# A change to a kernel

A Trainium2 kernel in Tile. Each change is traced through the code before it is run; then its result is given, and at the end why.

## The inputs

From the reference program:

~~~python
D_MODEL = 1024
BATCH = 1
SEQ = 1024
DEPTH = 1
D_MIX = D_MODEL
EPS = 1e-6
NEG = -1e30
FORCE = 1e6
F_FLOOR = 1e-30
NSA_HEADS = 8
NSA_KV_GROUPS = 2
NSA_HD = 64
CMP_LEN = 32
CMP_STRIDE = 16
CMP_HID = 256
SEL_BLOCK = 64
SEL_TOPK = 16
SEL_QBLOCK = 32
WINDOW = 512
WIN_QBLOCK = 128
HG_HEADS = 4
HG_DK = 128
HG_DV = 128
HG_CHUNK = 64
D_FF = 2752
NSA_WIDTH = NSA_HEADS * NSA_HD
HG_WIDTH = HG_HEADS * HG_DV
KV_W = NSA_KV_GROUPS * NSA_HD
IN_SIZES = (NSA_WIDTH, KV_W, KV_W, KV_W, KV_W, KV_W, KV_W, NSA_HEADS * 3,
            HG_HEADS * HG_DK, HG_HEADS * HG_DK, HG_WIDTH, HG_WIDTH)
IN_COLS = sum(IN_SIZES)
IN_SPLITS = tuple(int(v) for v in np.cumsum(IN_SIZES)[:-1])
kernel_name = "hymba_nsa_hgrn2_macaron_alibi"
_drawn_inputs = setup_inputs
def setup_inputs(seed: int = 0) -> dict:
    key = jax.random.key(seed)
    ks = jax.random.split(key, 20)
    nrm = lambda k, shape, s: jax.random.normal(k, shape, jnp.float32) * s
    gain = lambda k, shape: 1.0 + 0.02 * jax.random.normal(k, shape, jnp.float32)
    L = DEPTH
    return {
        "x": jax.random.normal(ks[0], (BATCH, SEQ, D_MODEL), jnp.float32),
        "ffn1_norm": gain(ks[1], (L, D_MODEL)),
        "ffn1_w_gu": nrm(ks[2], (L, D_MODEL, 2 * D_FF), D_MODEL ** -0.5),
        "ffn1_w_down": nrm(ks[3], (L, D_FF, D_MODEL), D_FF ** -0.5),
        "mix_norm": gain(ks[4], (L, D_MODEL)),
        "w_in": nrm(ks[5], (L, D_MODEL, IN_COLS), D_MODEL ** -0.5),
        "cmp_pos_k": nrm(ks[6], (L, CMP_LEN, NSA_HD), 0.02),
        "cmp_pos_v": nrm(ks[7], (L, CMP_LEN, NSA_HD), 0.02),
        "cmp_k_w1": nrm(ks[8], (L, CMP_LEN * NSA_HD, CMP_HID), (CMP_LEN * NSA_HD) ** -0.5),
        "cmp_k_w2": nrm(ks[9], (L, CMP_HID, NSA_HD), CMP_HID ** -0.5),
        "cmp_v_w1": nrm(ks[10], (L, CMP_LEN * NSA_HD, CMP_HID), (CMP_LEN * NSA_HD) ** -0.5),
        "cmp_v_w2": nrm(ks[11], (L, CMP_HID, NSA_HD), CMP_HID ** -0.5),
        "hgrn_lower_bound": nrm(ks[12], (L, HG_HEADS * HG_DK), 0.1),
        "hgrn_out_norm": gain(ks[13], (L, HG_DV)),
        "w_out": nrm(ks[14], (L, D_MIX, D_MODEL), D_MIX ** -0.5),
        "ffn2_norm": gain(ks[15], (L, D_MODEL)),
        "ffn2_w_gu": nrm(ks[16], (L, D_MODEL, 2 * D_FF), D_MODEL ** -0.5),
        "ffn2_w_down": nrm(ks[17], (L, D_FF, D_MODEL), D_FF ** -0.5),
        "final_norm": gain(ks[18], (D_MODEL,)),
    }
def setup_inputs(seed=0):
    import zlib
    import numpy as np
    out = dict(_drawn_inputs(seed))
    spreads = {}
    factors = {'ffn1_norm': 5.719,
     'mix_norm': 4.62,
     'cmp_pos_k': 200.0,
     'cmp_pos_v': 200.0,
     'hgrn_out_norm': 19.886,
     'ffn2_norm': 21.707,
     'final_norm': 24.589}
    for name, (base, spread) in spreads.items():
        noise = np.random.default_rng([zlib.crc32(name.encode()), seed]).standard_normal(out[name].shape)
        drawn = base * np.exp(spread * noise) if base else spread * noise
        out[name] = __import__('jax').numpy.asarray(drawn.astype(out[name].dtype))
    for name, factor in factors.items():
        out[name] = (out[name] * factor).astype(out[name].dtype)
    return out
~~~

## The kernel

This version passes the check below. Parts that the changes do not touch are left out, as marked.

~~~python
import math
from contextlib import ExitStack
import numpy as np
import concourse.bass as bass
import concourse.tile as tile
from concourse import mybir
F32 = mybir.dt.float32
F32R = mybir.dt.float32r
I32 = mybir.dt.int32
U8 = mybir.dt.uint8
BF = mybir.dt.bfloat16
AF = mybir.ActivationFunctionType
OP = mybir.AluOpType
PSUM = bass.MemoryType.PSUM
DRAM = bass.MemoryType.DRAM
S, D, FF = 1024, 1024, 2752
NT = S // 128
KT = D // 128
EPS = 1e-6
MAGIC = float(0x5F3759DF)
def gu_cols(j):
    n = min(128, FF - j * 128)
# ... lines 23 to 29 stand in the diff
TILED = {"ffn1_w_gu": GU, "w_in": WIN, "w_out": WOUT, "ffn2_w_gu": GU}
def offsets(spec):
    at, o = {}, 0
    for k, cols in spec.items():
        n = sum(b - a for a, b in cols)
        at[k] = o, n
        o += n * D
    return at
def tiled(w, spec):
    out = []
    for cols in spec.values():
        t = np.concatenate([w[:, a:b] for a, b in cols], axis=1)
        out.append(t.reshape(KT, 128, -1).transpose(1, 0, 2).reshape(-1))
    return np.concatenate(out)
def layout(inputs):
# ... lines 45 to 48 left out
    a["gt"] = np.concatenate([a[k][0].reshape(KT, 128).T for k in ("ffn1_norm", "mix_norm", "ffn2_norm")], axis=1)
# ... lines 50 to 52 left out
class Net:
# ... lines 54 to 57 left out
    def wsrc(self, name, key):
        o, n = self.off[name][key]
        return self.i[name][o:o + n * D].rearrange("(p k c) -> p k c", p=128, k=KT)
    def nm(self, s):
        self.n += 1
        return f"{s}_{self.n}"
    def consts(self, ctx):
        tc, nc = self.tc, self.nc
        c = self.cp = ctx.enter_context(tc.tile_pool(name="const", bufs=1))
# ... lines 67 to 73 left out
        self.gb = self.cp.tile([128, D], F32, name=self.nm("gb"), tag="gb")
        self.nc.sync.dma_start(out=self.gb[:], in_=ap.to_broadcast([128, D]))
    def load_gains_t(self):
        self.gt = self.cp.tile([128, 3 * KT], F32, name="gt")
        self.nc.scalar.dma_start(out=self.gt[:], in_=self.i["gt"])
    def banks(self, ctx, **tags):
        self.ps = ctx.enter_context(self.tc.tile_pool(name=self.nm("ps"), bufs=1, space=PSUM, reuse_waits="tile"))
        self.tags = tags
    def bank(self, tag="a"):
        return self.ps.tile([128, 512], F32, name=self.nm("b"), tag=tag, bufs=self.tags[tag])
    def split(self, hi, lo, src, hi_eng="pool", lo_eng="dve"):
        nc = self.nc
        if hi_eng == "pool":
            nc.gpsimd.tensor_scalar(out=hi, in0=src, scalar1=1.0, scalar2=1.0, op0=OP.mult, op1=OP.mult)
        else:
            nc.scalar.activation(out=hi, in_=src, func=AF.Copy)
        eng = nc.gpsimd if lo_eng == "pool" else nc.vector
        eng.tensor_tensor(out=lo, in0=src, in1=hi.bitcast(F32), op=OP.subtract)
    def mm3(self, ps, wh, wl, xh, xl, first, last):
        mm = self.nc.tensor.matmul
        mm(ps, wh, xh, start=first, stop=False)
        mm(ps, wh, xl, start=False, stop=False)
        mm(ps, wl, xh, start=False, stop=last)
    def rsqrt(self, pool, ss, n, count, tag, more=None):
# ... lines 98 to 100 left out
        if more is None:
            nc.vector.tensor_scalar(out=v, in0=ss, scalar1=1.0 / count, scalar2=EPS, op0=OP.mult, op1=OP.add)
        else:
            nc.vector.scalar_tensor_tensor(out=v, in0=ss, scalar=EPS, in1=more, op0=OP.add, op1=OP.add)
        nc.vector.tensor_scalar(out=y.bitcast(I32), in0=v.bitcast(I32), scalar1=-0.5, scalar2=MAGIC,
                                op0=OP.mult, op1=OP.add)
        nc.vector.tensor_scalar(out=u, in0=v, scalar1=-0.5, scalar2=None, op0=OP.mult)
        for _ in range(3):
            if n == 1:
                nc.vector.scalar_tensor_tensor(out=a, in0=y, scalar=y, in1=u, op0=OP.mult, op1=OP.mult)
            else:
                nc.vector.tensor_tensor(out=a, in0=y, in1=y, op=OP.mult)
                nc.vector.tensor_tensor(out=a, in0=a, in1=u, op=OP.mult)
            nc.vector.scalar_tensor_tensor(out=y, in0=a, scalar=1.5, in1=y, op0=OP.add, op1=OP.mult)
# ... lines 115 to 117 left out
    def norm_rows(self, pool, h, half):
# ... lines 119 to 126 left out
        for i in range(4):
            xn = pool.tile([128, D], F32, name=self.nm("xn"), tag="xn", bufs=4)
            if i % 2:
                nc.gpsimd.tensor_scalar(out=xn[:], in0=h[half * 4 + i][:], scalar1=r[i], scalar2=1.0, op0=OP.mult, op1=OP.mult)
            else:
                nc.vector.tensor_scalar(xn[:], h[half * 4 + i][:], r[i], None, op0=OP.mult)
            xs.append(xn)
        return xs
    def norm_cols(self, xs, xh, xl, half, tag, gi):
        nc = self.nc
        for kt in range(KT):
            b = self.bank(tag)
            for i in range(4):
                nc.tensor.transpose(b[:, i * 128:(i + 1) * 128], xs[i][:, kt * 128:(kt + 1) * 128], self.ident[:])
            g = self.gt[:, gi * KT + kt:gi * KT + kt + 1]
            hi = xh[kt // 2][half][:, kt % 2, :]
            nc.scalar.activation(out=hi, in_=b[:], func=AF.Copy, scale=g)
            nc.vector.scalar_tensor_tensor(out=xl[kt // 2][half][:, kt % 2, :], in0=b[:], scalar=g,
                                           in1=hi.bitcast(F32), op0=OP.mult, op1=OP.subtract)
    def normR(self, pool, h, half, ones, R, hr):
# ... lines 147 to 152 left out
        b = self.bank("b") if half else self.b0
        dg = pool.tile([128, 4, 128], F32, name=self.nm("dg"), tag="jk", bufs=1)
        nc.vector.tensor_tensor(out=dg[:], in0=self.ident[:, None, :].to_broadcast([128, 4, 128]),
                                in1=y[:, :, None].to_broadcast([128, 4, 128]), op=OP.mult)
# ... lines 157 to 159 left out
    def splitT(self, raw, X, kt, half, gi):
        nc = self.nc
        kp, e = kt // 2, kt % 2
        nc.sync.dma_start(out=raw[:, e, :], in_=self.i["xt"][kt * 128:kt * 128 + 128, half * 512:half * 512 + 512])
        g = self.gt[:, gi * KT + kt:gi * KT + kt + 1]
        hi = X[0][kp][half][:, e, :]
# ... lines 166 to 174 left out
        for _ in range(9):
            nc.tensor.matmul(b[:], z[:, 128:256], z[:, :512], start=True, stop=True)
    def xt_tiles(self, pool, halves=(0, 1), kps=range(4)):
        t = [[[None, None] for _ in range(4)] for _ in range(2)]
        for half in halves:
            for kp in kps:
                for hl in range(2):
                    t[hl][kp][half] = pool.tile([128, 2, 512], F32R, name=self.nm("xT"), tag="xT", bufs=16)
        return t
    def wtile(self, pool, name, key, todo=None):
        nc, W = self.nc, self.WW
        src = self.wsrc(name, key)
        n = src.shape[2]
        h = pool.tile([128, KT, W], F32R, name=self.nm("wh"), tag="wh", bufs=2)
        l = pool.tile([128, KT, W], F32R, name=self.nm("wl"), tag="wl", bufs=2)
        raw = [pool.tile([128, 4, W], F32, name=self.nm("wr"), tag="wr", bufs=2) for _ in range(2)]
        def part(k0, m, *how):
            k = slice(k0, k0 + m)
            r = raw[k0 // 4][:, k0 % 4:k0 % 4 + m, :n]
            nc.sync.dma_start(out=r, in_=src[:, k])
            self.split(h[:, k, :n], l[:, k, :n], r, *how)
        if todo is None:
            for kh in range(2):
                part(kh * 4, 4)
        else:
            todo += [part]
        return [[t[:, kt, :n] for kt in range(KT)] for t in (h, l)]
    def wpages(self, name, key):
        src = self.wsrc(name, key)
        h, l = [], []
        for kp in range(4):
            raw = self.ap.tile([128, 2, 256], F32, name=self.nm("wr"), tag="kr", bufs=4)
            self.nc.sync.dma_start(out=raw[:], in_=src[:, 2 * kp:2 * kp + 2])
            th, tl = (self.qp.tile([128, 2, 256], F32R, name=self.nm("wq"), tag="qa", bufs=16) for _ in range(2))
            self.split(th[:], tl[:], raw[:])
            h += [th[:, 0, :], th[:, 1, :]]
            l += [tl[:, 0, :], tl[:, 1, :]]
        return h, l
    def gemm_fm(self, ps, w, c0, n, x, half):
        for _ in self.gemm_fm_steps(ps, w, c0, n, x, half):
            pass
    def gemm_fm_steps(self, ps, w, c0, n, x, half):
        for kt in range(KT):
# ... lines 218 to 223 left out
        for kt in range(KT):
# ... lines 225 to 229 left out
    def ffn(self, pool, wp, h, x, name, first, norm=None, early=None, mid=None, njt=22, chunk=2):
        nc = self.nc
        w_down = self.i[name + "_w_down"][0]
        for j0 in range(0, njt, chunk):
            js = list(range(j0, min(j0 + chunk, njt)))
            HT = {}
            DW = {}
            w = dict(first) if j0 == 0 else {}
            def evac(j, half, g, u):
# ... lines 239 to 245 left out
                hh = pool.tile([128, 512], F32R, name=self.nm("hh"), tag="ht", bufs=8)
                hl = n == 128 and pool.tile([128, 512], F32R, name=self.nm("hl"), tag="ht", bufs=8)
# ... lines 248 to 280 left out
            for ch in range(2):
                for j in js:
                    n = min(128, FF - j * 128)
                    raw = pool.tile([128, 512], F32, name=self.nm("dr"), tag="dr", bufs=3)
# ... lines 285 to 292 left out
            for tt in range(NT):
                if mid and tt == 4 and j0 + chunk >= njt:
                    mid()
                for ch in range(2):
                    b = self.bank("b")
                    c0 = (tt % 4) * 128
                    for j in js:
                        n = min(128, FF - j * 128)
                        hh, hl = HT[j, tt // 4]
# ... lines 302 to 310 left out
        for _ in self.gemm_tm_steps(ps, w, n, x, tt):
            pass
    def gemm_tm_steps(self, ps, w, n, x, tt):
        half, c0 = tt // 4, (tt % 4) * 128
        for kt in range(KT):
# ... lines 316 to 324 left out
    def mixer_consts(self, tp):
        nc, c = self.nc, self.cp
        tmp = tp.tile([128, 4, 128], F32, name="ctmp", tag="sg", bufs=2)
# ... lines 328 to 347 left out
        nc.vector.tensor_tensor(out=e[:], in0=lb[:], in1=lb[:], op=OP.subtract)
        nc.scalar.activation(out=e[:], in_=e[:], func=AF.Exp)
        nc.vector.reciprocal(out=r[:], in_=e[:])
        nc.vector.tensor_tensor(out=e[:], in0=e[:], in1=r[:], op=OP.mult)
        self.lb = c.tile([128, 4], F32, name="lbv")
        self.lb1 = c.tile([128, 4], F32, name="lb1")
        nc.vector.tensor_tensor(out=self.lb[:], in0=e[:], in1=e[:], op=OP.subtract)
        nc.vector.tensor_scalar(self.lb1[:], self.lb[:], -1.0, 1.0, op0=OP.mult, op1=OP.add)
        self.onorm = c.tile([128, 1], F32, name="onorm")
        nc.sync.dma_start(out=self.onorm[:], in_=self.i["hgrn_out_norm"].rearrange("o d -> d o"))
    def hgrn_proj(self, p, wp, x, hh, u):
        nc = self.nc
        w = self.wtile(wp, "w_in", ("qf", hh))
        for half in range(2):
            t = u[half]
            b = self.bank()
            yield from self.gemm_fm_steps(b[:], w, 0, 128, x, half)
            q = t["q"] = p.tile([128, 512], F32, name=self.nm("q"), tag="qfk", bufs=12)
            nc.scalar.activation(out=q[:], in_=b[:], func=AF.Sigmoid)
            nc.vector.tensor_tensor(out=q[:], in0=b[:], in1=q[:], op=OP.mult)
            b = self.bank()
            yield from self.gemm_fm_steps(b[:], w, 128, 128, x, half)
# ... lines 370 to 372 left out
            nc.scalar.activation(out=k[:], in_=b[:], func=AF.Sigmoid, scale=-1.0)
            nc.vector.tensor_scalar(f[:], f[:], self.lb1[:, hh:hh + 1], self.lb[:, hh:hh + 1], op0=OP.mult, op1=OP.add)
            nc.vector.tensor_scalar(f[:], f[:], 1e-30, None, op0=OP.max)
            nc.vector.tensor_scalar(k[:], k[:], self.lb1[:, hh:hh + 1], None, op0=OP.mult)
        w = self.wtile(wp, "w_in", ("vg", hh))
        for half in range(2):
# ... lines 379 to 381 left out
            for c in range(4):
                b = self.bank()
                self.gemm_tm(b[:, :256], w, 256, x, half * 4 + c)
                nc.scalar.activation(out=g[:, c, :], in_=b[:, 128:256], func=AF.Sigmoid)
                nc.vector.tensor_tensor(out=g[:, c, :], in0=b[:, 128:256], in1=g[:, c, :], op=OP.mult)
                nc.scalar.activation(out=v[:, c, :], in_=b[:, 0:128], func=AF.Copy)
                yield
    def hgrn_unit(self, p, t, half, states, mo):
# ... lines 390 to 392 left out
        A = p.tile([128, 4, 128], F32, name=self.nm("A"), tag="A", bufs=2)
        ft = p.tile([128, 512], F32, name=self.nm("ft"), tag="ft", bufs=2)
        def score(m=128):
            b = self.bank("b")
# ... lines 397 to 408 left out
        nc.vector.tensor_tensor(out=q[:], in0=q[:], in1=f[:], op=OP.mult)
        nc.vector.tensor_tensor(out=A[:], in0=b, in1=bc(self.ident), op=OP.mult)
        F, o = f[:], 0
        for l in range(7):
# ... lines 413 to 418 left out
            nc.vector.tensor_tensor(out=qv, in0=qv, in1=F2[:, :, 0:1].to_broadcast([128, n, m]), op=OP.mult)
            nc.vector.tensor_tensor(out=kv, in0=kv, in1=F2[:, :, 1:2].to_broadcast([128, n, m]), op=OP.mult)
            nc.vector.tensor_tensor(out=ft[:, o:o + n], in0=F2[:, :, 0], in1=F2[:, :, 1], op=OP.mult)
            if m < 32:
                nc.vector.copy_predicated(out=A[:], mask=bc(self.lev[l]), data=b)
            else:
                for i in range(0, 128, 2 * m):
                    sl = slice(i, i + m), slice(None), slice(i + m, i + 2 * m)
                    nc.scalar.activation(out=A[sl], in_=b[sl], func=AF.Copy)
            F = ft[:, o:o + n]
            o += n
            yield
        b = self.bank("b")
# ... lines 432 to 434 left out
        KTt = p.tile([128, 4, 128], F32, name=self.nm("KT"), tag="KT", bufs=2)
        nc.scalar.activation(out=KTt[:], in_=b[:].rearrange("p (c t) -> p c t", c=4), func=AF.Copy)
        yield
        nst = 4 if half == 0 else 3
        ub = self.bank("b")
        for c in range(nst):
            mm(ub[:, c * 128:c * 128 + 128], KTt[:, c, :], v[:, c, :], start=True, stop=True)
        for c in range(nst):
            ns = p.tile([128, 128], F32, name=self.nm("st"), tag="st", bufs=8)
# ... lines 444 to 446 left out
            else:
                nc.vector.scalar_tensor_tensor(out=ns[:], in0=states[-1][:], scalar=F[:, c:c + 1], in1=us,
                                               op0=OP.mult, op1=OP.add)
            states.append(ns)
        sts = states[half * 4:half * 4 + 4]
        yield
        ob = self.bank("b")
        for c in range(4):
            s = slice(c * 128, c * 128 + 128)
            mm(ob[:, s], A[:, c, :], v[:, c, :], start=True, stop=sts[c] is None)
            if sts[c] is not None:
                mm(ob[:, s], q[:, s], sts[c][:], start=False, stop=True)
        yield
# ... lines 460 to 463 left out
                                 accum_out=ss[:, c:c + 1])
        r = self.rsqrt(p, ss[:], 4, 128, "hr")
        for c in range(4):
            nc.vector.scalar_tensor_tensor(out=o4[:, c, :], in0=ob[:, c * 128:c * 128 + 128], scalar=r[:, c:c + 1],
                                           in1=g[:, c, :], op0=OP.mult, op1=OP.mult)
        yield
        b = self.bank("b")
        for c in range(4):
# ... lines 472 to 478 stand in the diff
        for half in range(2):
            for s, r in enumerate(raw):
                b = self.bank()
# ... lines 482 to 493 stand in the diff
        self.vcm = sp.tile([64, 2, 64], F32, name="vcm")
        nc.vector.tensor_scalar(self.kch[:, :, 63], self.ident[:, 0:2], 0.0, None, op0=OP.mult)
        nc.vector.tensor_scalar(self.kcl[:, 63:64], self.ident[:, 0:1], 0.0, None, op0=OP.mult)
# ... lines 497 to 503 stand in the diff
            for par in range(2):
                for ih in range(2):
                    for g in range(2):
                        pb = slice(par * 64, par * 64 + 64)
                        src = v[g * 64:g * 64 + 64, par::2, ih:ih + 63]
                        pc = posT[pb, s * 16 + ih * 8:s * 16 + ih * 8 + 8]
                        nc.vector.tensor_tensor(out=fl[pb, ih * 8:ih * 8 + 8, g, :], in0=src,
                                                in1=pc[:, :, None].to_broadcast([64, 8, 63]), op=OP.add)
                yield
            hb = [self.bank("b") for _ in range(2)]
            for i in range(0, 16, 2):
                w1t = p.tile([128, 2, 256], F32, name=self.nm("w1"), tag="kr", bufs=4)
                nc.sync.dma_start(out=w1t[:], in_=w1[:, i:i + 2, :])
                for ii in range(2):
                    for m in range(2):
# ... lines 519 to 525 stand in the diff
            if s == 0:
                b = self.bank("b")
                for m in range(2):
                    mm(b[:64, :126], w2t[:, m, :], hid[:, m, :], start=m == 0, stop=m == 1)
                for g in range(2):
                    src = b[0:64, g * 63:g * 63 + 63]
                    for r in range(2):
                        nc.vector.tensor_copy(out=self.kch[r * 64:r * 64 + 64, g, :63], in_=src)
                    nc.vector.tensor_tensor(out=self.kcl[g * 64:g * 64 + 64, :63], in0=src,
                                            in1=self.kch[0:64, g, :63].bitcast(F32), op=OP.subtract)
            else:
                b = self.bank("b")
                for g in range(2):
                    for m in range(2):
                        mm(b[:63, g * 64:g * 64 + 64], hid[:, m, g * 63:g * 63 + 63], w2t[:, m, :],
# ... lines 541 to 543 left out
    def att_proj_kv(self, p, wp, x):
        nc = self.nc
        w = self.wtile(wp, "w_in", "v")
        self.vraw = p.tile([128, 8, 256], F32, name="vraw", tag="vraw")
        self.gate = p.tile([128, 8, 24], F32, name="gate")
        for tt in range(8):
            b = self.bank()
            self.gemm_tm(b[:, :280], w, 280, x, tt)
            nc.scalar.activation(out=self.vraw[:, tt, :], in_=b[:, :256], func=AF.Copy)
            nc.scalar.activation(out=self.gate[:, tt, :], in_=b[:, 256:280], func=AF.Sigmoid)
            yield
        w = self.wtile(wp, "w_in", "k")
        self.kraw = [[None, None], [None, None]]
        for s in range(2):
            for half in range(2):
                b = self.bank()
                yield from self.gemm_fm_steps(b[:], w, s * 128, 128, x, half)
# ... lines 561 to 586 stand in the diff
        nc.gpsimd.iota(d[:], pattern=[[1, 1024]], base=-896, channel_multiplier=-1,
                       allow_small_or_imprecise_dtypes=True)
        nc.gpsimd.affine_select(out=d[:], in_=d[:], pattern=[[-1, 1024]], base=896, channel_multiplier=1,
                                compare_op=OP.is_ge, fill=-1e30)
        self.dsel = d
        d = p.tile([128, 640], F32, name="dwin")
        nc.gpsimd.iota(d[:], pattern=[[1, 640]], base=-512, channel_multiplier=-1,
                       allow_small_or_imprecise_dtypes=True)
        nc.gpsimd.affine_select(out=d[:], in_=d[:], pattern=[[-1, 640]], base=512, channel_multiplier=1,
                                compare_op=OP.is_ge, fill=-1e30)
        nc.gpsimd.affine_select(out=d[:], in_=d[:], pattern=[[1, 640]], base=-1, channel_multiplier=-1,
                                compare_op=OP.is_ge, fill=-1e30)
        self.dwin = d
        d = p.tile([128, 120], F32, name="dcmp")
        nc.gpsimd.iota(d[:], pattern=[[16, 120]], base=31 - 16 * 56, channel_multiplier=-1,
                       allow_small_or_imprecise_dtypes=True)
        nc.gpsimd.affine_select(out=d[:], in_=d[:], pattern=[[-16, 120]], base=16 * 56 - 31, channel_multiplier=1,
                                compare_op=OP.is_ge, fill=-1e30)
        self.dcmp = d
# ... lines 606 to 629 stand in the diff
        h = g * 4 + hh
        slope = 2.0 ** -(h + 1)
# ... lines 632 to 638 stand in the diff
        def seg(ka, kl, w, dst, tab, mi):
            b = self.bank()
            mm(b[:, :w], qa[:, qc], ka, start=True, stop=False)
            mm(b[:, :w], qa[rows, qc], kl, start=False, stop=True)
            br, j = mi
            out = st[:, br:br + 1] if j == 0 else st[:, 9 + br:10 + br]
            nc.vector.tensor_tensor_reduce(out=dst, in0=b[:, :w], in1=tab, op0=OP.add, op1=OP.max, scale=slope,
                                           scalar=-3.0e38 if j == 0 else st[:, br:br + 1], accum_out=out)
            return out
        mx = []
        for br, s in ((1, 0), (2, 1)):
            k0 = 0 if s == 0 else lo
            j = 0
            for half in range(2):
                a, e = max(k0, half * 4), min(qb + 1, half * 4 + 4)
# ... lines 654 to 657 left out
                if s == 0:
                    dst, tab = P1[:, a * 128:e * 128], self.dsel[:, 896 + (a - qb) * 128:896 + (e - qb) * 128]
                else:
                    dst = P2[:, (a - lo) * 128:(e - lo) * 128]
                    tab = self.dwin[:, 512 + (a - qb) * 128:512 + (e - qb) * 128]
                m = seg(self.KA[s, g, half][:, kc], self.KL[s, half][rows, kc], w, dst, tab, (br, j))
                j += 1
            mx.append((br, m))
        m = seg(self.kch[:, g, :], self.kcl[rows, :], 64, P2[:, 640:704], self.dcmp[:, 56 - 8 * qb:120 - 8 * qb], (0, 0))
        mx.append((0, m))
        for br, m in mx:
            nc.vector.tensor_scalar(st[:, 3 + br:4 + br], m, -1.0, None, op0=OP.mult)
        rng = {1: P1[:, :(qb + 1) * 128], 2: P2[:, :(qb + 1 - lo) * 128], 0: P2[:, 640:704]}
        for br in (1, 2, 0):
            nc.scalar.activation(out=rng[br], in_=rng[br], func=AF.Exp, bias=st[:, 3 + br:4 + br],
                                 accum_out=st[:, 6 + br:7 + br])
        nc.vector.reciprocal(out=st[:, 6:9], in_=st[:, 6:9])
        for br in (1, 2, 0):
            nc.gpsimd.tensor_scalar(out=rng[br], in0=rng[br], scalar1=st[:, 6 + br:7 + br],
                                    scalar2=self.gate[:, qb, h * 3 + br:h * 3 + br + 1], op0=OP.mult, op1=OP.mult)
        return P1, P2
    def att_pv(self, p, g, qb, Ps, raw, M):
        nc = self.nc
        mm = nc.tensor.matmul
        lo = max(0, qb - 4)
        v = self.vraw
        blocks = [(0, kb * 128, 128, v[:, kb, g * 64:g * 64 + 64]) for kb in range(qb + 1)]
        blocks += [(1, (kb - lo) * 128, 128, v[:, kb, 128 + g * 64:192 + g * 64]) for kb in range(lo, qb + 1)]
        blocks += [(1, 640, 63, self.vcm[:63, g, :])]
        O = self.bank("o")
        ts = []
        def pv(n):
            i, c, w, v = blocks[n]
            pb = slice(n % 2 * 64, n % 2 * 64 + 64)
            mm(O[pb], v, ts[n][:w], start=n < 2, stop=n >= len(blocks) - 2, tile_position=(0, n % 2 * 64))
        parts = 0
        for n, (i, c, w, v) in enumerate(blocks):
            if n * 4 >= parts * len(blocks):
                parts += 1
                yield
            b = self.bank("b")
            for hh in range(4):
                nc.tensor.transpose(b[:w, hh * 128:hh * 128 + 128], Ps[hh][i][:, c:c + w], self.ident[:])
            t = p.tile([128, 512], F32, name=self.nm("pt"), tag="pt", bufs=5)
            self.evac += 1
            if self.evac % 5 < 3:
                nc.scalar.activation(out=t[:w], in_=b[:w], func=AF.Copy)
            else:
                nc.vector.tensor_copy(out=t[:w], in_=b[:w])
            ts.append(t)
            if n % 2 and n > 2:
                pv(n - 3)
# ... lines 710 to 724 stand in the diff
        for cq in range(4):
            c = slice(cq * 256, cq * 256 + 256)
            w = self.wpages("w_out", cq)
            for tt in range(half * 4, half * 4 + 4):
                r = p.tile([128, 256], F32, name=self.nm("res"), tag="res", bufs=4)
                row = hspill[tt * 128:(tt + 1) * 128, c]
                nc.sync.dma_start(out=r[:], in_=row)
                b = self.bank("w")
                for _ in self.gemm_tm_steps(b[:, :256], w, 256, M, tt):
                    yield
                nc.vector.tensor_tensor(out=r[:], in0=b[:, :256], in1=r[:], op=OP.add)
                nc.sync.dma_start(out=row, in_=r[:])
def body(ctx, tc, ins, out):
    nc = tc.nc
    net = Net(tc, ins, out)
    net.consts(ctx)
    net.WW = 280
    x = ins["x"][0]
    hspill = ctx.enter_context(tc.tile_pool(name="spill", bufs=1, space=DRAM)).tile([S, D], F32, name="hspill")
    pool = lambda c, name, side=None: c.enter_context(tc.tile_pool(name=name, bufs=1, side=side, reuse_waits="tile"))
    def banks(c=[None], **tags):
        if c[0] is not None:
            c[0].close()
        c[0] = ExitStack()
# ... lines 749 to 751 left out
    xp = net.xp = pool(ctx, "xp")
    cw = ExitStack()
    wp = pool(cw, "wp1")
    with ExitStack() as cf:
        hp = pool(cf, "h1", "right")
        np_ = pool(cf, "n1", "right")
        pp = pool(cf, "f1", "right")
        h = [hp.tile([128, D], F32, name=f"h{tt}") for tt in range(NT)]
        ld = lambda tt: nc.sync.dma_start(out=h[tt][:], in_=x[tt * 128:(tt + 1) * 128, :])
        X = net.xt_tiles(xp)
# ... lines 762 to 767 left out
        raws = lambda: [np_.tile([128, 2, 512], F32, name=net.nm("xn"), tag="xn", bufs=4) for _ in range(4)]
        raw, todo = raws(), []
        w = {0: net.wtile(wp, "ffn1_w_gu", 0, todo)}
        for kt in range(KT):
            net.splitT(raw[kt // 2], X, kt, 0, 0)
            if kt % 2 == 0:
                todo[0](kt, 2, "act")
        w[1] = net.wtile(wp, "ffn1_w_gu", 1)
        for tt in range(4):
            ld(tt)
        raw = raws()
        for kt in range(KT):
            net.splitT(raw[kt // 2], X, kt, 1, 0)
        for tt in range(4, NT):
            ld(tt)
        Y = {}
        def mid():
            Y["w"] = net.wtile(wp, "w_in", "c")
            Y["x"] = net.xt_tiles(xp)
            net.normT(np_, Y["x"][0], Y["x"][1], h, 0, "a", 1)
        net.ffn(pp, wp, h, X, "ffn1", w, (R, hr, lambda half: net.normR(np_, h, half, ones[:], R, hr)),
                lambda: net.mixer_consts(pp), mid)
        wc, X = Y["w"], Y["x"]
        net.normT(np_, X[0], X[1], h, 1, "b", 1)
        for tt in range(NT):
            nc.sync.dma_start(out=hspill[tt * 128:(tt + 1) * 128, :], in_=h[tt][:])
    mohg = {}
    with ExitStack() as cm:
        mop = pool(cm, "mo", "right")
        sp = pool(cm, "small", "right")
        ap_ = net.ap = pool(cm, "att", "right")
# ... lines 799 to 805 stand in the diff
                    dense = net.hgrn_proj(hg, wp, X, hh, u) if hh < 4 else net.att_proj_kv(ap_, wp, X)
                    for _ in chain:
                        next(dense, None)
                    for _ in dense:
                        pass
                    if hh < 4:
                        if hh % 2 == 0:
                            for half in range(2):
                                mohg[hh // 2, half] = mop.tile([128, 2, 512], F32, name=f"mohg{hh}{half}", tag="mo", bufs=4)
# ... lines 815 to 866 stand in the diff
        for kp in range(4):
            m_tiles(kp, 1)
        for kp in (2, 3):
            net.split(M[0][kp][1][:], M[1][kp][1][:], mohg[kp - 2, 1][:], "act")
        h = [None] * NT
        def h_tiles(p, tts):
            for tt in tts:
                h[tt] = p.tile([128, D], F32, name=f"g{tt}")
                nc.sync.dma_start(out=h[tt][:], in_=hspill[tt * 128:(tt + 1) * 128, :])
        h_tiles(pool(ctx, "h2a"), range(4, 8))
        for tt in range(4, 8):
            c = slice(tt * 128 - 512, tt * 128 - 384)
            for kp in range(2):
                net.split(M[0][kp][1][:, :, c], M[1][kp][1][:, :, c], raw[kp, 1][:, :, c], "act")
        X = net.xt_tiles(xp, (0,))
        for cq in range(4):
            for tt in range(4, 8):
                if tt == 4:
                    w2 = net.wtile(wp, "w_out", cq + 1) if cq < 3 else net.wtile(wp, "ffn2_w_gu", 0)
                b = net.bank()
                net.gemm_tm(b[:, :256], w, 256, M, tt)
                hv = h[tt][:, cq * 256:cq * 256 + 256]
                nc.vector.tensor_tensor(out=hv, in0=b[:, :256], in1=hv, op=OP.add)
                if tt == 4 and cq == 1:
                    xs = net.norm_rows(np_, h, 0)
                if tt == 4 and cq == 2:
                    net.norm_cols(xs, X[0], X[1], 0, "b", 2)
            w = w2
            if cq == 0:
                cq_.close()
                h_tiles(pool(ctx, "h2b"), range(4))
                np_ = pool(ctx, "n2")
    t = net.xt_tiles(xp, (1,))
    for hl in range(2):
        for kp in range(4):
            X[hl][kp][1] = t[hl][kp][1]
    pp = pool(ctx, "f2", "right")
    net.normT(np_, X[0], X[1], h, 1, "b", 2)
    order = range(NT)
    net.ffn(pp, wp, h, X, "ffn2", {0: w})
    net.load_gain(ins["final_norm"][None, :])
    for n, tt in enumerate(order):
# ... lines 909 to 912 left out
        for i, c in enumerate(cols):
            junk = np_.tile([128, D], BF, name=net.nm("jk"), tag="jk", bufs=1)
            nc.scalar.activation(out=junk[:, c], in_=h[tt][:, c], func=AF.Square, scale=D ** -0.5,
                                 accum_out=ss[:, i:i + 1])
            if not last:
                nc.gpsimd.tensor_tensor(out=y[:, c], in0=h[tt][:, c], in1=net.gb[:, c], op=OP.mult)
        r = net.rsqrt(pp, ss[:, 0:1], 1, 1, "rs", ss[:, 1:2] if last else None)
        for c in cols:
            if n < 4:
                nc.scalar.activation(out=y[:, c], in_=y[:, c], func=AF.Copy, scale=r)
            elif not last:
                nc.gpsimd.tensor_scalar(out=y[:, c], in0=y[:, c], scalar1=r, scalar2=1.0, op0=OP.mult, op1=OP.mult)
            else:
                nc.vector.scalar_tensor_tensor(out=y[:, c], in0=h[tt][:, c], scalar=r, in1=net.gb[:, c],
                                               op0=OP.mult, op1=OP.mult)
            nc.sync.dma_start(out=out[0, tt * 128:(tt + 1) * 128, c], in_=y[:, c])
    banks.__defaults__[0][0].close()
def kernel(**inputs):
# ... lines 931 to 938 left out
    with tile.TileContext(nc) as tc:
        with ExitStack() as ctx:
# ... lines 941 to 943 left out
~~~

## The check

Each version is built for the chip and then run in the instruction-level simulator with its race detector on. The run must end, and the outputs must be finite and agree with the reference within bounds. A version can fail by a data race, a semaphore race, a deadlock, NaN or inf, wrong values, a read of memory that it has not written, or a refusal by the build. The simulator fills memory that was never written with NaN and refuses most reads of bytes that still belong to an earlier tile. Tile gives a tile its slot at its first write; tiles of one tag take their slots in the order in which the code first writes them, while other ready work may be reordered; a deadlock over slots is found when the kernel is built. The race detector takes semaphore waits and drains, with what follows from them, as order. Queue order serves between TensorE's matmuls and transposes, except in the row-tile case below; on another engine it does not order a compute instruction's write after an earlier compute instruction's read, whatever the distance. It also counts as data races, when nothing orders them, two engines on one PSUM bank and 32-partition quadrant, reads included; two matmuls from different row tiles of one tiling mode into one bank and quadrant; and two Pool instructions in which different Q7 cores both read or both write the same 16 partitions, the cores being counted from each operand's start partition. A wait on an engine's compute instruction covers its earlier compute instructions. Most reads of SBUF or PSUM bytes last written under another tensor's name are refused, padding included.

## Change 1, to the kernel above

~~~diff
--- before.py
+++ after.py
@@ -23,7 +23,7 @@
     return [(j * 128, j * 128 + n), (FF + j * 128, FF + j * 128 + n)]
 GU = {j: gu_cols(j) for j in range(22)}
 WIN = {"c": [(512, 768)], "v": [(896, 1024), (1152, 1304)], "k": [(768, 896), (1024, 1152)]}
-WIN.update({("q", g): [(g * 256, g * 256 + 256)] for g in range(2)})
+WIN.update({("q", i): [(i * 128, i * 128 + 128)] for i in range(4)})
 WIN.update({("qf", i): [(1304 + 128 * i, 1432 + 128 * i), (1816 + 128 * i, 1944 + 128 * i)] for i in range(4)})
 WIN.update({("vg", i): [(2328 + 128 * i, 2456 + 128 * i), (2840 + 128 * i, 2968 + 128 * i)] for i in range(4)})
 WOUT = {c: [(c * 256, c * 256 + 256)] for c in range(4)}
@@ -472,7 +472,7 @@
             nc.tensor.transpose(b[:, c * 128:c * 128 + 128], o4[:, c, :], self.ident[:])
         nc.scalar.activation(out=mo, in_=b[:], func=AF.Copy, scale=self.onorm[:, 0:1])
         yield
-    def compress(self, p, mop, sp, w, x):
+    def compress(self, p, hg, mop, sp, w, x):
         nc = self.nc
         mm = nc.tensor.matmul
         raw = [mop.tile([128, 1024], F32, name=self.nm("cr"), tag="mo", bufs=4) for _ in range(2)]
@@ -482,12 +482,12 @@
                 self.gemm_fm(b[:], w, s * 128, 128, x, half)
                 nc.scalar.activation(out=r[:, half * 512:half * 512 + 512], in_=b[:], func=AF.Copy)
         yield
-        pos = p.tile([32, 128], F32, name="pos")
+        pos = hg.tile([32, 128], F32, name="pos", tag="st", bufs=8)
         nc.sync.dma_start(out=pos[0:16, :], in_=self.i["cmp_pos_k"][0].rearrange("(i l) d -> i (l d)", l=2))
         nc.sync.dma_start(out=pos[16:32, :], in_=self.i["cmp_pos_v"][0].rearrange("(i l) d -> i (l d)", l=2))
         b = self.bank("b")
         nc.tensor.transpose(b[:, :32], pos[:], self.ident[:32, :32])
-        posT = p.tile([128, 32], F32, name="posT")
+        posT = hg.tile([128, 32], F32, name="posT", tag="st", bufs=8)
         nc.vector.tensor_copy(out=posT[:], in_=b[:, :32])
         self.kch = sp.tile([128, 2, 64], F32R, name="kch")
         self.kcl = sp.tile([128, 64], F32R, name="kcl")
@@ -497,7 +497,7 @@
         for s in range(2):
             w1 = self.i["cmp_v_w1" if s else "cmp_k_w1"][0].rearrange("(i p) c -> p i c", p=128)
             w2 = self.i["cmp_v_w2" if s else "cmp_k_w2"][0].rearrange("(m p) c -> p m c", p=128)
-            w2t = p.tile([128, 2, 64], F32, name=self.nm("w2"), tag="w2", bufs=2)
+            w2t = hg.tile([128, 2, 64], F32, name=self.nm("w2"), tag="st", bufs=8)
             nc.sync.dma_start(out=w2t[:], in_=w2)
             fl = p.tile([128, 16, 2, 63], F32, name=self.nm("fl"), tag="vraw")
             v = raw[s][:].rearrange("p (c l) -> p l c", l=16)
@@ -519,7 +519,7 @@
                         mm(hb[m][:, :126], w1t[:, ii, m * 128:m * 128 + 128], fl[:, i + ii, :, :],
                            start=i + ii == 0, stop=i + ii == 15)
                 yield
-            hid = p.tile([128, 2, 126], F32, name=self.nm("hid"), tag="hid")
+            hid = hg.tile([128, 2, 126], F32, name=self.nm("hid"), tag="A", bufs=2)
             for m in range(2):
                 nc.scalar.activation(out=hid[:, m, :], in_=hb[m][:, :126], func=AF.Gelu_apprx_tanh)
             yield
@@ -561,26 +561,29 @@
                 r = p.tile([128, 512], F32, name=self.nm("kr"), tag="kr", bufs=4)
                 nc.scalar.activation(out=r[:], in_=b[:], func=AF.Copy)
                 self.kraw[s][half] = r
-    def att_proj_q(self, p, wp, x):
-        nc = self.nc
-        self.QA = {}
-        for g in range(2):
-            w = self.wtile(wp, "w_in", ("q", g))
-            for half in range(2):
-                for m in range(2):
-                    b = self.bank()
-                    self.gemm_fm(b[:], w, m * 128, 128, x, half)
-                    for e in range(2):
-                        h = g * 4 + m * 2 + e
-                        sc = 2.0 ** (h - 2)
-                        t = p.tile([128, 512], F32R, name=self.nm("qa"), tag="qa", bufs=16)
-                        hi = t[g * 64:g * 64 + 64, :]
-                        lo = t[64 - g * 64:128 - g * 64, :]
-                        src = b[e * 64:e * 64 + 64, :]
-                        nc.scalar.activation(out=hi, in_=src, func=AF.Copy, scale=sc)
-                        nc.vector.scalar_tensor_tensor(out=lo, in0=src, scalar=sc, in1=hi.bitcast(F32),
-                                                       op0=OP.mult, op1=OP.subtract)
-                        self.QA[h, half] = t
+    def att_proj_q(self, p, wp, x, half, tag):
+        nc = self.nc
+        for i in range(4):
+            g, m = i // 2, i % 2
+            w = self.wtile(wp, "w_in", ("q", i))
+            b = self.bank(tag)
+            for kt in range(KT):
+                self.mm3(b[:], w[0][kt], w[1][kt], x[0][kt // 2][half][:, kt % 2, :], x[1][kt // 2][half][:, kt % 2, :],
+                         kt == 0, kt == KT - 1)
+                if kt < KT - 1:
+                    yield
+            for e in range(2):
+                h = g * 4 + m * 2 + e
+                sc = 2.0 ** (h - 2)
+                t = p.tile([128, 512], F32R, name=self.nm("qa"), tag="qa", bufs=16)
+                hi = t[g * 64:g * 64 + 64, :]
+                lo = t[64 - g * 64:128 - g * 64, :]
+                src = b[e * 64:e * 64 + 64, :]
+                nc.scalar.activation(out=hi, in_=src, func=AF.Copy, scale=sc)
+                nc.vector.scalar_tensor_tensor(out=lo, in0=src, scalar=sc, in1=hi.bitcast(F32),
+                                               op0=OP.mult, op1=OP.subtract)
+                self.QA[h, half] = t
+            yield
     def att_tables(self, p):
         nc = self.nc
         d = self.cp.tile([128, 1024], F32, name="dsel", tag="gb")
@@ -606,24 +609,19 @@
         gv = self.gate[:, 0, :]
         nc.gpsimd.affine_select(out=gv.rearrange("p (h b) -> p h b", b=3)[:, :, 0], in_=gv.rearrange("p (h b) -> p h b", b=3)[:, :, 0],
                                 pattern=[[0, 8]], base=-31, channel_multiplier=1, compare_op=OP.is_ge, fill=0.0)
-    def att_kv(self, p):
-        nc = self.nc
-        self.KA = {}
-        self.KL = {}
-        self.evac = 0
+    def att_kv(self, p, half):
+        nc = self.nc
         for s in range(2):
-            for half in range(2):
-                self.KL[s, half] = p.tile([128, 512], F32R, name=self.nm("kl"), tag="kl", bufs=4)
+            self.KL[s, half] = p.tile([128, 512], F32R, name=self.nm("kl"), tag="kl", bufs=2)
         for g in range(2):
             pb = slice(g * 64, g * 64 + 64)
-            for half in range(2):
-                for s in range(2):
-                    r = self.kraw[s][half][pb, :]
-                    ka = self.KA[s, g, half] = p.tile([128, 512], F32R, name=self.nm("ka"), tag="ka", bufs=8)
-                    nc.scalar.activation(out=ka[pb, :], in_=r, func=AF.Copy)
-                    nc.vector.tensor_copy(out=ka[64 - g * 64:128 - g * 64, :], in_=r)
-                    nc.vector.tensor_tensor(out=self.KL[s, half][pb, :], in0=r, in1=ka[pb, :].bitcast(F32),
-                                            op=OP.subtract)
+            for s in range(2):
+                r = self.kraw[s][half][pb, :]
+                ka = self.KA[s, g, half] = p.tile([128, 512], F32R, name=self.nm("ka"), tag="ka", bufs=4)
+                nc.scalar.activation(out=ka[pb, :], in_=r, func=AF.Copy)
+                nc.vector.tensor_copy(out=ka[64 - g * 64:128 - g * 64, :], in_=r)
+                nc.vector.tensor_tensor(out=self.KL[s, half][pb, :], in0=r, in1=ka[pb, :].bitcast(F32),
+                                        op=OP.subtract)
     def att_soft(self, p, g, qb, hh):
         nc = self.nc
         mm = nc.tensor.matmul
@@ -632,7 +630,12 @@
         qa = self.QA[h, qb // 4]
         qc = slice((qb % 4) * 128, (qb % 4) * 128 + 128)
         rows = slice(g * 64, g * 64 + 64)
-        P1 = self.xp.tile([128, 1024], F32, name=self.nm("P"), tag="xT", bufs=16)
+        if qb >= 4:
+            P1 = self.xp.tile([128, 1024], F32, name=self.nm("P"), tag="xT", bufs=16)
+        else:
+            if hh % 2 == 0:
+                self.P1 = self.xp.tile([128, 2, 512], F32, name=self.nm("P"), tag="xT", bufs=16)
+            P1 = self.P1[:, hh % 2, :]
         P2 = p.tile([128, 704], F32, name=self.nm("P2"), tag="P2", bufs=8)
         st = p.tile([128, 12], F32, name=self.nm("sm"), tag="sm", bufs=8)
         lo = max(0, qb - 4)
@@ -710,15 +713,15 @@
                 pv(n - 2)
         for n in range(len(blocks) // 2 * 2 - 2, len(blocks)):
             pv(n)
-        tmp = p.tile([64, 4, 128], F32, name=self.nm("ot"), tag="ot", bufs=2)
+        tmp = p.tile([64, 4, 128], F32, name=self.nm("ot"), tag="ot", bufs=1)
         nc.scalar.activation(out=tmp[:], in_=O[64:128].rearrange("p (h q) -> p h q", h=4), func=AF.Copy)
         qc = slice((qb % 4) * 128, (qb % 4) * 128 + 128)
+        r = p.tile([128, 2, 128], F32, name=self.nm("os"), tag="os", bufs=2)[:] if M else raw[:, :, qc]
         for e in range(2):
-            t = tmp[:, e::2, :]
-            o = raw[e * 64:e * 64 + 64, :, qc]
-            nc.vector.tensor_tensor(out=o, in0=O[0:64].rearrange("p (h q) -> p h q", h=4)[:, e::2, :], in1=t, op=OP.add)
+            nc.vector.tensor_tensor(out=r[e * 64:e * 64 + 64], in0=O[0:64].rearrange("p (h q) -> p h q", h=4)[:, e::2, :],
+                                    in1=tmp[:, e::2, :], op=OP.add)
         if M:
-            self.split(M[0][:, :, qc], M[1][:, :, qc], raw[:, :, qc])
+            self.split(M[0][:, :, qc], M[1][:, :, qc], r)
     def wout(self, p, M, half, hspill):
         nc = self.nc
         mm = nc.tensor.matmul
@@ -799,7 +802,7 @@
         with cw:
             with ExitStack() as ch:
                 hg = pool(ch, "hg", "right")
-                chain = net.compress(ap_, mop, sp, wc, X)
+                chain = net.compress(ap_, hg, mop, sp, wc, X)
                 next(chain)
                 for hh in range(5):
                     u = [{}, {}]
@@ -815,52 +818,64 @@
                         states = [None]
                         chain = zip(*[net.hgrn_unit(hg, u[half], half, states, mohg[hh // 2, half][:, hh % 2, :])
                                       for half in range(2)])
-            cq_ = ExitStack()
-            qp = net.qp = pool(cq_, "q", "right")
-            net.att_proj_q(qp, wp, X)
-        ck = ExitStack()
-        kp = pool(ck, "k", "right")
-        net.att_kv(kp)
+        cq_, ck, ca, cw = (ExitStack() for _ in range(4))
+        qp = net.qp = pool(cq_, "q", "right")
+        wp = pool(cw, "wq")
+        net.WW = 128
+        net.QA, net.KA, net.KL, net.evac = {}, {}, {}, 0
+        dense = net.att_proj_q(qp, wp, X, 0, "a")
+        net.att_kv(pool(ck, "k0", "right"), 0)
+        sp2 = pool(ca, "soft", "right")
+        net.att_tables(sp2)
+        for _ in dense:
+            pass
         banks(a=3, b=3, o=1, w=1)
+        dense = net.att_proj_q(qp, wp, X, 1, "w")
         M = [[[None, None] for _ in range(4)] for _ in range(2)]
         def m_tiles(kp, half):
             t = net.xt_tiles(xp, (half,), (kp,))
             for hl in range(2):
                 M[hl][kp][half] = t[hl][kp][half]
-        with ExitStack() as ca:
-            sp2 = pool(ca, "soft")
-            net.att_tables(sp2)
-            pv, wo = None, None
-            raw = {}
-            for half in range(2):
-                for qb in range(4 * half, 4 * half + 4):
-                    for g in range(2):
-                        Ps = []
-                        for hh in range(4):
-                            Ps.append(net.att_soft(sp2, g, qb, hh))
-                            if wo:
-                                next(wo, None)
-                            if pv and hh:
+        pv = None
+        raw = {}
+        for half in range(2):
+            if half:
+                cw.close()
+                kp1 = pool(cw, "k1")
+                net.att_kv(kp1, 1)
+            for qb in range(4 * half, 4 * half + 4):
+                for g in range(2):
+                    Ps = []
+                    for hh in range(4):
+                        Ps.append(net.att_soft(sp2, g, qb, hh))
+                        next(dense, None)
+                        if pv and hh:
+                            next(pv, None)
+                            if hh == 1:
                                 next(pv, None)
-                                if hh == 1:
-                                    next(pv, None)
-                        for _ in pv or ():
-                            pass
-                        if (g, half) not in raw:
-                            if half == 0:
-                                m_tiles(g, 0)
-                                m_tiles(2 + g, 0)
-                                net.split(M[0][2 + g][0][:], M[1][2 + g][0][:], mohg[g, 0][:])
-                            elif g == 0:
-                                wo = net.wout(sp2, M, 0, hspill)
-                            raw[g, half] = mop.tile([128, 2, 512], F32, name=f"ao{g}{half}", tag="mo", bufs=4)
-                        pv = net.att_pv(sp2, g, qb, Ps, raw[g, half], None if half else [M[hl][g][0] for hl in range(2)])
-            for _ in wo:
-                pass
-            w = net.wpages("w_out", 0)
-            for _ in pv:
-                pass
+                    for _ in pv or ():
+                        pass
+                    if (g, half) not in raw:
+                        if half == 0:
+                            m_tiles(g, 0)
+                        elif g == 0:
+                            for i in range(2):
+                                m_tiles(2 + i, 0)
+                                net.split(M[0][2 + i][0][:], M[1][2 + i][0][:], mohg[i, 0][:])
+                            dense = net.wout(kp1, M, 0, hspill)
+                        raw[g, half] = half and mop.tile([128, 2, 512], F32, name=f"ao{g}", tag="mo", bufs=4)
+                    pv = net.att_pv(sp2, g, qb, Ps, raw[g, half], None if half else [M[hl][g][0] for hl in range(2)])
+            if half == 0:
+                for _ in dense:
+                    pass
+        for _ in dense:
+            pass
+        w = net.wpages("w_out", 0)
+        for _ in pv:
+            pass
+        ca.close()
         ck.close()
+        cw.close()
         banks(a=4, b=4)
         wp = pool(ctx, "wp3")
         net.WW = 256
~~~

### Trace

1. Hunks in order.
 - `WIN`: two 256-column q keys become four of 128.
 - `compress`: takes `hg`; `pos`, `posT`, `w2t` move to tag "st" (8 slots), `hid` to tag "A" (2 slots).
 - `att_proj_q`: a generator over one half and one bank tag, with yields.
 - `att_kv`: one half per call, "kl" 2 slots, "ka" 4.
 - `att_soft`: for `qb < 4` two heads share one "xT" tile.
 - `att_pv`: "ot" 1 slot, new "os" 2 slots; half 0 no longer uses a `mo` tile.
 - `body`: pools q, k0, soft on the right; wq, then k1, on the left; q half 1 interleaved in bank "w"; `m_tiles(2+i, 0)` moved into half 1; `wout` uses `kp1`.

2. Weight layout. Is column order kept? Key `("q", i)` covers i*128 to i*128+128, and the head is `g * 4 + m * 2 + e` with g = i//2, m = i%2. For i = 3, column 384 is g*256 + m*128 = 384. `offsets` and `tiled` walk the same dict, so address and data agree. `net.WW = 128` makes `wh` [128,8,128] and n = 128. `mm3(b[:], w[0][kt], w[1][kt], ...)` gives 128 feature rows by 512 tokens, one bank. Same values.

3. Tags in `hg`. "st" holds [128,128] fp32, 512 B; `w2t` is 2*64*4 = 512 B, `pos` 512 B, `posT` 128 B. `compress` needs at most four of eight slots. `hid` is 1008 B in "A", whose slot is 2048 B. Could the state tiles block on them? At hh = 0, `for _ in chain: next(dense, None)` exhausts `compress` before any `hgrn_unit` is created, so all reads come earlier in the code than the first `ns` and `A`. `hg` is still open then. `pos` is written in rows 0:16 and 16:32 before the transpose reads 32 rows. Closed.

4. "kr" and "qa".
 - `kraw` fills all four "kr" slots. Half 0 is read by `att_kv(k0, 0)`, half 1 by `att_kv(kp1, 1)` at the top of half 1. The next "kr" writer is `wpages`, first stepped in batch (qb 4, g 1), later in the code. No circle.
 - "qa": 8 tiles for half 0 and 8 for half 1 make 16. The first `wpages` in `wout` wants 8; `QA[h, 0]` was last read at qb = 3, so 8 are free. cq = 1 wants 8 after the matmuls of cq = 0, which precede it. The final `wpages("w_out", 0)` comes after `dense` is drained and all `att_soft` calls are done. Closed.

5. Is `QA[h, 1]` ready for qb = 4? Each i yields 7 times in the kt loop and once after the evacuation, 8 in all, 32 for four. Half 0 makes 4*2*4 = 32 calls of `next(dense, None)`, then `for _ in dense: pass` finishes. The last evacuation precedes `cw.close()`. Closed.

6. "xT", 16 slots, by first write. The mixer's `X` holds 16; half 0's eight free after the first projection, half 1's eight stay until the second ends.
 - Batch (0,0): P takes 2 slots (heads 0-1, 2-3). Live besides X half 1: 2.
 - Batch (0,1): P 2 more, 4. Then pv(0,0) ends with the split into M[.][0][0], 2 more: 6; P(0,0) has been transposed and is free: 4.
 - Batch (1,0): P 2, then M for g = 1, 2: live is P(0,1) 2, P(1,0) 2, M 4 = 8. With X that is 16 exactly.
 - Middle batch (2,1): new P 2, previous P 2, M 4 = 8 again.
 Could the last P wait on something later? It waits for the transposes of the batch before the previous one, all emitted by `for _ in pv or (): pass`.
 - Half 1, batch (4,0): P one slot a head, 4; P(3,1) 2; M 4 = 10, and X half 1 is done.
 - After it `m_tiles(2 + i, 0)` and the splits add 4: M 8, P 4. Batch (4,1): 16. Batch (5,0) needs P(4,0), drained by then.
 - Last: M half 1 (8) is first written after the last reads of the P tiles and of M half 0. Fits.

7. Shared `P1`. `self.P1[:, hh % 2, :]` is [128,512]; the widest use is (qb+1)*128 = 512 at qb = 3. The transposes read c to c+128 with c at most 384, all written by `seg`. For qb < 4, would half = 1 in `seg`'s loop reach `KA[s, g, 1]`, which no longer exists? a = 4 and e = qb+1 is at most 4, so w would be 0 or negative, for which no legal matmul exists. The lines that guard this are left out (654 to 657); a non-empty range occurs only with qb at least 4, after `att_kv(kp1, 1)`.

8. `att_pv`. In half 0, `raw` is 0 and M is a list, so `r` is the "os" tile and `raw` is not indexed. Both 64-row parts of `r` are written by VectorE, then `split` reads all 128 rows: GpSimd reads and writes SBUF only, legal. The add has one PSUM input, O, as the Trainium skill's PSUM page demands. In half 1, `r = raw[:, :, qc]` on the `ao` tile. "ot" with one slot: the next activation waits for the two adds, which come earlier. Closed.

9. "mo", 4 slots, full of `mohg`. `ao0` and `ao1` need two. `mohg[i, 0]` is read by the split in batch (4,0), before the first write of `ao0` in pv(4,0). `mohg[., 1]` is read later and keeps its two. Closed.

10. Does `wout` for half 0 see finished M? M[.][1][0] gets its last columns in pv(3,1), drained before `dense = net.wout(kp1, M, 0, hspill)`; M[2], M[3] are split just above. Tile tracks these reads.

11. PSUM: 3+3+1+1 = 8 banks. Bank "w" serves q half 1, then `wout`, never both. The matmuls of q half 1 use all 128 rows, so no row-tile pair is added; other groups interleaved with it lie in other banks. The first projection runs on "a" of the earlier pool and is drained before `banks(...)`.

12. Pool order. Right: mo, small, att, q, k0, soft; closes are soft, k0, later q. Left: xp, then wq; wq closes, k1 opens, k1 closes, wp3 opens. Every close is at its side's top. `dense` is drained before `kp1` closes and `pv` before `ca.close()`.

13. Space in bytes, half 0. xp 65536; wq 8192+8192+4096 = 20480; mo 16384; small 1280; att 8192+768+8192 = 17152; q 32768; k0 8192+4096 = 12288; soft: dwin 2560, dcmp 480, P2 22528, sm 512 padded, pt 10240, ot 2048, os 2048 = 40416. Sum 206304. Known constants: gb 4096, ident 512, gt 96, three small vectors 96, about 4800, giving about 211104. The limit is about 208 KiB. The mask tiles are left out, as are other constants; five uint8 [128,128] masks would add 640, leaving about 1,100 for the rest.
 The same sum before the change: 65536+16384+1280+19840 (with pos, posT, w2, hid)+32768+24576+40416 (ot two slots)+4096 (res) = 204896. Growth is 1408. Half 1 has k1 at 16384 in place of wq, so it is smaller. The printed lines show no overflow, but the constants cannot be fully formed.

14. Weighing. No data, slot or ordering fault was found. The riskiest new access is P1 in half 0 beside X half 1, filling exactly 16 "xT" slots; `for _ in pv or (): pass` closes it. The residual risk is the space of step 13, where a refusal by the build would come first. A pass is expected.

Verdict before the run: it passes the check (chance of passing: 79 in 100).

### Result

The version passed the check.

## Why change 1 passed

A near version deadlocked:

~~~text
DeadlockException: Deadlock detected!
Tile gb_2683_17188 (needed by I-17189, InstDMACopy from kernel.py::76) is waiting for a slot of tag 'gb' of pool 'const' (bufs=1); all of that tag's slots are held by dsel_8057.
Tile ao00_8367 (needed by I-8511, InstTensorTensor from kernel.py::723) is waiting for a slot of tag 'mo' of pool 'mo' (bufs=4); all of that tag's slots are held by mohg00_5515, mohg01_5516, mohg20_6781, mohg21_6782.
Tile b_1166_8567 (needed by I-8568, InstMatmult from kernel.py::645) is waiting for a slot of tag 'a' of pool 'ps_1087' (bufs=3); all of that tag's slots are held by b_1154_8521, b_1164_8559, b_1165_8563.
[cut]
~~~

From that version to this one (the hunks that bear on the fault; 3 others are left out):

~~~diff
--- before.py
+++ after.py
@@ -715,13 +714,13 @@
         for n in range(len(blocks) // 2 * 2 - 2, len(blocks)):
             pv(n)
-        tmp = p.tile([64, 4, 128], F32, name=self.nm("ot"), tag="ot", bufs=2)
+        tmp = p.tile([64, 4, 128], F32, name=self.nm("ot"), tag="ot", bufs=1)
         nc.scalar.activation(out=tmp[:], in_=O[64:128].rearrange("p (h q) -> p h q", h=4), func=AF.Copy)
         qc = slice((qb % 4) * 128, (qb % 4) * 128 + 128)
+        r = p.tile([128, 2, 128], F32, name=self.nm("os"), tag="os", bufs=2)[:] if M else raw[:, :, qc]
         for e in range(2):
-            t = tmp[:, e::2, :]
-            o = raw[e * 64:e * 64 + 64, :, qc]
-            nc.vector.tensor_tensor(out=o, in0=O[0:64].rearrange("p (h q) -> p h q", h=4)[:, e::2, :], in1=t, op=OP.add)
+            nc.vector.tensor_tensor(out=r[e * 64:e * 64 + 64], in0=O[0:64].rearrange("p (h q) -> p h q", h=4)[:, e::2, :],
+                                    in1=tmp[:, e::2, :], op=OP.add)
         if M:
-            self.split(M[0][:, :, qc], M[1][:, :, qc], raw[:, :, qc])
+            self.split(M[0][:, :, qc], M[1][:, :, qc], r)
     def wout(self, p, M, half, hspill):
         nc = self.nc
@@ -865,5 +864,5 @@
                                 net.split(M[0][2 + i][0][:], M[1][2 + i][0][:], mohg[i, 0][:])
                             dense = net.wout(kp1, M, 0, hspill)
-                        raw[g, half] = mop.tile([128, 2, 512], F32, name=f"ao{g}{half}", tag="mo", bufs=MO)
+                        raw[g, half] = half and mop.tile([128, 2, 512], F32, name=f"ao{g}", tag="mo", bufs=4)
                     pv = net.att_pv(sp2, g, qb, Ps, raw[g, half], None if half else [M[hl][g][0] for hl in range(2)])
             if half == 0:
~~~

The place most likely to break is tag "mo", whose four slots hold `mohg` for both pairs and halves. This change moves the split of `mohg[i, 0]` from half 0 to the first batch of half 1, so nothing frees a slot during half 0.

The near version still gave half 0 an "ao" tile in that tag, first written by the add in `att_pv`. The message names it: ao00_8367, needed by an InstTensorTensor, waits while mohg00, mohg01, mohg20 and mohg21 hold all four slots. Later code had to release them, and that code lies behind the blocked tile. The "gb" and "a" lines are likely consequences; the printed part does not say.

Here `half and mop.tile(...)` gives 0 in half 0. The sum goes to `p.tile([128, 2, 128], ..., tag="os", bufs=2)`, which `split` reads at once. In half 1 the splits of `mohg[i, 0]` precede the first write of `ao0`, so two slots are free for two tiles. `MO` was already 4, so that edit changes nothing.

The deciding rule, from the check's text and the message: a tile takes its slot at its first write, and a deadlock over slots is found at the build.

On a chip. No chip run of this version is shown, and a pass in the simulator leaves that open.

The trace in hindsight. The forecast was right. Step 9 decided it, with step 8: `ao0` and `ao1` need two of four slots, and the two `mohg[i, 0]` reads come first. Step 14 ranked the "xT" count as riskiest instead, though the near run broke at "mo". Recounted: 32 yields against 32 calls, 8 banks, 16 "xT" slots at the peak, 206304 bytes for the pools and a growth of 1408 all hold. Step 7 rested on left-out lines for the guard, and step 13 guessed the mask tiles; the pass settles that the build has room and that no illegal segment is issued.

To carry over. When a change delays the last read of tiles that fill a tag, find the next first write in that tag and check that the delayed reads precede it in the code, or that the new tile has another tag.
